# A change to a kernel

A Trainium2 kernel in raw Bass. Each change is traced through the code before it is run; then its result is given, and at the end why.

## The inputs

From the reference program:

~~~python
D_MODEL = 1024
BATCH = 1
SEQ = 512
DEPTH = 2
DEC_BATCH = 1
DEC_SEQ = 256
PAST_LEN = 128
GRID_W = 64
NORM_EPS = 1e-6
GLA_HEADS = 4
GLA_DK = 64
GLA_DV = 128
GLA_RANK = 16
GLA_GATE_NORM = 16.0
GLA_CHUNK = 64
FNET_GROUPS = 4
FNET_GW = 128
ATTN_HEADS = 8
KV_HEADS = 2
HEAD_DIM = 128
ROPE_THETA = 10000.0
Q_BLOCK = 128
FFN_HIDDEN = -(-8 * D_MODEL // (3 * 256)) * 256
AB_IN = 2 * GLA_HEADS * GLA_DK + 2 * GLA_HEADS * GLA_DV + 2 * GLA_RANK + FNET_GROUPS * FNET_GW
AB_OUT = GLA_HEADS * GLA_DV + FNET_GROUPS * FNET_GW
C_IN = (ATTN_HEADS + 2 * KV_HEADS) * HEAD_DIM
kernel_name = 'hybrid_gla_fnet_axial_gqa_encoder'
_drawn_inputs = setup_inputs
def setup_inputs(seed: int = 0) -> dict:
    key = jax.random.key(seed)
    ks = jax.random.split(key, 24)
    ne = (DEPTH + 1) // 2
    no = DEPTH // 2
    f32 = jnp.float32
    def nrm(k, shape, scale):
        return jax.random.normal(k, shape, f32) * scale
    def gain(k, shape):
        return 1.0 + 0.01 * jax.random.normal(k, shape, f32)
    return {
        'x_prompt': nrm(ks[0], (BATCH, SEQ, D_MODEL), 1.0),
        'x_sample': nrm(ks[1], (DEC_BATCH, DEC_SEQ, D_MODEL), 1.0),
        'ab_norm': gain(ks[2], (ne, D_MODEL)),
        'ab_w_in': nrm(ks[3], (ne, D_MODEL, AB_IN), D_MODEL ** -0.5),
        'gla_up_f': nrm(ks[4], (ne, GLA_RANK, GLA_HEADS * GLA_DK), GLA_RANK ** -0.5),
        'gla_bias_f': nrm(ks[5], (ne, GLA_HEADS * GLA_DK), 0.1),
        'gla_up_b': nrm(ks[6], (ne, GLA_RANK, GLA_HEADS * GLA_DK), GLA_RANK ** -0.5),
        'gla_bias_b': nrm(ks[7], (ne, GLA_HEADS * GLA_DK), 0.1),
        'gla_out_norm': gain(ks[8], (ne, GLA_DV)),
        'ab_w_out': nrm(ks[9], (ne, AB_OUT, D_MODEL), AB_OUT ** -0.5),
        'c_norm': gain(ks[10], (no, D_MODEL)),
        'c_w_in': nrm(ks[11], (no, D_MODEL, C_IN), D_MODEL ** -0.5),
        'c_q_norm': gain(ks[12], (no, HEAD_DIM)),
        'c_k_norm': gain(ks[13], (no, HEAD_DIM)),
        'c_w_out': nrm(ks[14], (no, ATTN_HEADS * HEAD_DIM, D_MODEL), (ATTN_HEADS * HEAD_DIM) ** -0.5),
        'ffn_norm': gain(ks[15], (DEPTH, D_MODEL)),
        'ffn_w_gate': nrm(ks[16], (DEPTH, D_MODEL, FFN_HIDDEN), D_MODEL ** -0.5),
        'ffn_w_up': nrm(ks[17], (DEPTH, D_MODEL, FFN_HIDDEN), D_MODEL ** -0.5),
        'ffn_w_down': nrm(ks[18], (DEPTH, FFN_HIDDEN, D_MODEL), FFN_HIDDEN ** -0.5),
    }
def setup_inputs(seed=0):
    import zlib
    import numpy as np
    out = dict(_drawn_inputs(seed))
    spreads = {}
    factors = {'ab_norm': 5.455,
     'gla_bias_f': 4.393,
     'gla_bias_b': 4.549,
     'gla_out_norm': 8.0,
     'c_norm': 8.0,
     'c_q_norm': 23.482,
     'c_k_norm': 8.0,
     'ffn_norm': 5.987}
    for name, (base, spread) in spreads.items():
        noise = np.random.default_rng([zlib.crc32(name.encode()), seed]).standard_normal(out[name].shape)
        drawn = base * np.exp(spread * noise) if base else spread * noise
        out[name] = __import__('jax').numpy.asarray(drawn.astype(out[name].dtype))
    for name, factor in factors.items():
        out[name] = (out[name] * factor).astype(out[name].dtype)
    return out
~~~

## The kernel

This version passes the check below. Parts that the changes do not touch are left out, as marked.

~~~python
from contextlib import ExitStack
import numpy as np
import concourse.bass as bass
import concourse.mybir as mybir
from concourse.alu_op_type import AluOpType as ALU
ACT = mybir.ActivationFunctionType
F32 = mybir.dt.float32
F32R = mybir.dt.float32r
AX = mybir.AxisListType
P = 128
D = 1024
KT = D // P
SEQ, DEC = 512, 256
TOK = SEQ + DEC
TT = TOK // P
# ... lines 16 to 18 left out
HEADS, DK, DV, RANK, CHUNK = 4, 64, 128, 16, 64
NCH = TOK // CHUNK
GATE_NORM = 16.0
FG, FW = 4, 128
# ... lines 23 to 36 left out
EARLY_UNITS, EARLY_KT = 3, AH - 3
C_UNITS = ([("k", j, (AH + j) * HD) for j in range(KVH)] + [("v", j, (AH + KVH + j) * HD) for j in range(KVH)]
           + [("q", j, j * HD) for j in range(AH)] + [("o", j, j * P) for j in range(EARLY_UNITS)])
QK = [(n, kind, j) for n, (kind, j, _) in enumerate(C_UNITS) if kind in "qk"]
# ... lines 41 to 47 left out
BASE, _n = {}, 0
for _name, _k in SEGMENTS:
    BASE[_name] = _n
    _n += _k
N_WEIGHTS = BASE["store"] - KT
FNET_END = BASE["ab_out"]
CHAIN = {"ab": 0, "o": 1, "ffn0": 1 + HEADS, "c": 2 + HEADS, "qk": 3 + HEADS, "ffn1": 3 + HEADS + len(QK)}
COL = {"ab": 0, "ffn0": KT, "c": 2 * KT, "ffn1": 3 * KT, "out": 4 * KT, "qn": 4 * KT + 1, "kn": 4 * KT + 2,
       "bias": 4 * KT + 3, "eps": 4 * KT + 7}
N_COL = 4 * KT + 8
SEQS = ((0, SEQ // CHUNK), (SEQ // CHUNK, NCH))
# ... lines 59 to 64 stand in the diff
    for _s, _len in ((0, SEQ), (SEQ, DEC)):
        for _q in range(_len // P):
            STEPS.append((len(ITEMS), _h, _s, _len, _q))
        ITEMS.append((_h, _s, _len))
# ... lines 69 to 75 left out
for _n, (_kind, _j, _) in enumerate(C_UNITS):
# ... lines 77 to 100 left out
def reads(n):
    return n + 1 - max(0, min(n + 1, FNET_END) - BASE["fnet"])
def trunk_kernel(nc, x_prompt, x_sample, ab_w_in, ab_w_out, c_w_in, c_w_out, w_gate, w_up, w_down,
                 columns, up_pad, tables, rope, dft, y_prompt, y_sample):
    ctx = ExitStack()
    with ctx:
        place = [-(-nc.sbuf_base // 32) * 32]
        def at(name, shape, offset, dt=F32):
            return nc.alloc_sbuf_tensor_at(name, [P, *shape], dt, offset=offset)
# ... lines 110 to 112 left out
        KB3 = TOK * 4
        x = at("x", [KT, TOK], fresh(KT * KB3))
        A = fresh(2 * KT * KB3)
        B = fresh(2 * KT * KB3)
# ... lines 117 to 127 left out
        ones = at("ones", [2], fresh(32))
# ... lines 129 to 138 left out
        pairA = at("pair_a", [KT, 2, TOK], A, F32R)
        pairB = at("pair_b", [KT, 2, TOK], B, F32R)
        T = [at(f"t{j}", [TOK], Treg + j * KB3) for j in range(6)]
# ... lines 142 to 146 left out
        v_ab = at("v_ab", [TT, HEADS * DV], B + 8 * KB3)
        r_ab = at("r_ab", [4, TOK], B + 12 * KB3)
        f_ab = at("f_ab", [FG, TOK], Dreg)
        o_ab = at("o_ab", [HEADS, TOK], Dreg + 4 * KB3)
        reset = at("reset", [2, TOK], Dreg + 8 * KB3)
        ranks = T[0]
        qpad = at("qpad", [HEADS, TOK], A)
        kintok = at("kintok", [2, TT, 2, P], A + 4 * KB3)
# ... lines 155 to 161 stand in the diff
        wave = at("wave", [2, FG, TT, 2 * FW], A, F32R)
        kpair = at("kpair", [KVH, 2, TOK], Dreg, F32R)
        v_c = at("v_c", [TT, KVH * HD], Dreg + 4 * KB3)
        v_flat = [T[5], sumsq]
        ropes = at("ropes", [2, TOK], Dreg + 6 * KB3)
        probs = [T[5], sumsq, upw]
# ... lines 168 to 170 left out
        unit_ps = ctx.enter_context(nc.psum_tensor("unit_ps", [P, 2, 2, 512], F32))
        misc_ps = ctx.enter_context(nc.psum_tensor("misc_ps", [P, 4, 512], F32))
# ... lines 173 to 176 left out
        def sem(name):
            return ctx.enter_context(nc.semaphore(name))
# ... lines 179 to 183 left out
        unit_done, unit_read = sem("unit_done"), sem("unit_read")
        h_hi, h_lo = sem("h_hi"), sem("h_lo")
        sq_ready, sq_summed, sum_zeroed = sem("sq_ready"), sem("sq_summed"), sem("sum_zeroed")
        colsum_done, root_done, inv_done = sem("colsum_done"), sem("root_done"), sem("inv_done")
        bc_done, bc_read = sem("bc_done"), sem("bc_read")
# ... lines 189 to 194 left out
        r_silu = sem("r_silu")
# ... lines 196 to 199 left out
        kv_done, kv_added, state_sum = sem("kv_done"), sem("kv_added"), sem("state_sum")
        att_done, att_masked = sem("att_done"), sem("att_masked")
        o_done, o_read = sem("o_done"), sem("o_read")
        osq_ready, o_gated = sem("osq_ready"), sem("o_gated")
        mixed_hi, mixed_lo = sem("mixed_hi"), sem("mixed_lo")
        f_hi, f_lo = sem("f_hi"), sem("f_lo")
        wave_done, wave_hi, wave_lo = sem("wave_done"), sem("wave_hi"), sem("wave_lo")
        y_done = sem("y_done")
# ... lines 208 to 215 left out
        def flip_bank(j):
            return misc_ps[:, 2, :] if j % 2 == 0 else unit_ps[:, 1, 0, :]
        values_bank = unit_ps[:, 1, 1, :]
        def keys_banks(t):
            return misc_ps[:, 2 * t:2 * t + 2, :]
        def wave_product(eng, i):
            if i < FG * HT - 1:
# ... lines 223 to 231 stand in the diff
        @block.sync
        def _(sp):
            for half in range(2):
                features = slice(half * D // 2, (half + 1) * D // 2)
                for tiles, source in ((slice(0, SEQ // P), x_prompt), (slice(SEQ // P, TT), x_sample)):
                    sp.dma_start(x_tok[:, tiles, features],
                                 source[:, features].rearrange("(m p) d -> p m d", p=P)).then_inc(x_landed[half], 16)
            def weights(w, src, kt, slot=None):
# ... lines 240 to 242 left out
                sp.dma_start(raw[:, s, 0:kt, :], src.rearrange("(k p) n -> p k n", p=P)).then_inc(weights_landed[s], 16)
# ... lines 244 to 255 left out
            for layer in range(2):
                if layer:
# ... lines 258 to 262 left out
                    for n in range(KT):
                        first = EARLY_KT if n < EARLY_UNITS else 0
                        weights(BASE["c_out"] - KT + n, c_w_out[first * P:, n * P:(n + 1) * P], KT - first)
                first = 0
# ... lines 267 to 273 left out
            for n in range(KT):
                sp.wait_ge(unit_read, reads(BASE["store"] + n))
                sl = slice(n * P, (n + 1) * P)
                sp.dma_start(y_prompt[:, sl].rearrange("(m p) d -> p m d", p=P),
                             y_tok[:, 0:SEQ // P, sl]).then_inc(y_stored, 16)
                sp.dma_start(y_sample[:, sl].rearrange("(m p) d -> p m d", p=P),
                             y_tok[:, SEQ // P:, sl]).then_inc(y_stored, 16)
            sp.wait_ge(y_stored, 32 * KT)
        @block.tensor
        def _(pe):
            def product3(out, w_hi, w_lo, m_hi, m_lo, start, stop):
# ... lines 285 to 297 stand in the diff
                                        k == 0, k == kt - 1)
                last.then_inc(unit_done, 1)
            def column_sums(g, squares):
                for m in range(TT):
                    last = pe.matmul(misc_ps[:, 0, 2 * m:2 * m + 2], squares[:, m * P:(m + 1) * P], ones[:, :],
                                     start=True, stop=True)
                last.then_inc(colsum_done, 1)
            def broadcast(g):
                pe.wait_ge(inv_done, g + 1)
                if g:
                    pe.wait_ge(bc_read, broadcasts(g) - 1)
                for m in range(TT):
# ... lines 310 to 319 stand in the diff
                if n % (KT // 2) == 0:
                    pe.wait_ge(x_landed[n // (KT // 2)], 32)
                if n >= 2:
                    pe.wait_ge(unit_read, reads(n - 2))
                for m in range(TT):
                    last = pe.transpose(unit_ps[:, n % 2, m // HT, (m % HT) * P:(m % HT + 1) * P],
                                        x_tok[:, m, n * P:(n + 1) * P], ident)
                last.then_inc(unit_done, 1)
            def turn_keys(d, t):
                pe.wait_ge(k_gated, 2 * d + t + 1)
                if d == 0 and t == 0:
                    pe.wait_ge(vT_read, HEADS)
                elif d and t == 0:
                    pe.wait_ge(state_sum, NS)
                elif d:
                    pe.wait_ge(att_masked, TT)
                for m in range(TT):
                    last = pe.transpose(keys_banks(t)[:, m // HT, (m % HT) * P:(m % HT + 1) * P],
                                        kin[:, t, m * P:(m + 1) * P], ident)
# ... lines 339 to 345 stand in the diff
                    if k == 0:
                        pe.wait_ge(z_read, 4)
                    elif k >= 2:
                        pe.wait_ge(vT_read, k - 1)
                    for m in range(TT):
                        last = pe.transpose(misc_ps[:, 2 * (k % 2) + m // HT, (m % HT) * P:(m % HT + 1) * P],
# ... lines 352 to 358 stand in the diff
                    pe.wait_ge(bc_read, 1)
                    for t in range(2):
                        dt = 2 * (j - 2) + t
# ... lines 362 to 369 left out
            def keys_values(d, i):
                c = STATES[d][i][0]
                if i >= 2:
                    pe.wait_ge(state_sum, NS * d + i - 1)
                for t in range(2):
                    for e in range(2):
                        last = pe.matmul(misc_ps[e * DK:(e + 1) * DK, i % 2, t * P:(t + 1) * P],
                                         kintok[:, t, c // 2, c % 2, e * DK:(e + 1) * DK],
# ... lines 378 to 400 stand in the diff
                    pe.wait_ge(kintok_zeroed, 2)
                for i in range(NS):
# ... lines 403 to 432 stand in the diff
                    pe.wait_ge(bc_read, CHAIN["o"] + h - 1)
                else:
                    pe.wait_ge(o_read, 2 * TT)
                for m in range(TT):
                    last = pe.matmul(unit_ps[:, h % 2, m // HT, (m % HT) * P:(m % HT + 1) * P],
                                     inv_o[:, h * TT + m:h * TT + m + 1].to_broadcast([P, P]), ident,
                                     start=True, stop=True)
                last.then_inc(bc_done, 1)
            n = BASE["fnet"]
            for i in range(FG * HT):
# ... lines 443 to 452 left out
                last.then_inc(unit_done if i == FG * HT - 1 else wave_done, 1)
            pe.wait_ge(wave_lo, FG * HT)
            for j in range(4):
                n = BASE["fnet"] + 1 + j
                pe.wait_ge(lo_split, n - KT + 1)
                for g in range(FG):
                    for kk in range(2):
                        k = 2 * j + kk
                        part, m = k // 4, k % 4
                        last = product3(misc_ps[:, g, :], wave[:, 0, g, m, part * FW:(part + 1) * FW],
                                        wave[:, 1, g, m, part * FW:(part + 1) * FW],
                                        whi[:, n % 2, 4 * kk:4 * kk + 4, :], wlo[:, n % 2, 4 * kk:4 * kk + 4, :],
                                        k == 0, k == 7)
# ... lines 466 to 506 stand in the diff
                bank = 3 if QK[i][1] == "q" else 0
                if i:
                    pe.wait_ge(rot_read, 2 * i)
                for m in range(TT):
                    last = pe.matmul(misc_ps[:, bank, 2 * m:2 * m + 2], T[1][:, m * P:(m + 1) * P], ones[:, :],
                                     start=True, stop=True)
                last.then_inc(colsum_done, 1)
            def turn(i, half):
                pe.wait_ge(qk_gain, i + 1)
                pe.wait_ge(root_done, CHAIN["qk"] + i + 1)
# ... lines 517 to 521 left out
            def attention_scores(j):
                _, h, s0, ln, qt = STEPS[j]
# ... lines 524 to 531 left out
            def flip(j):
                ln = STEPS[j][3]
# ... lines 534 to 536 left out
                elif j == 1:
                    pe.wait_ge(vT_read, HEADS + KVH)
# ... lines 539 to 541 left out
            def values(a):
                h, s0, ln = ITEMS[a]
# ... lines 544 to 551 left out
            def between(slot):
                for what, i, *half in PLAN.get(slot, ()):
                    if what == "sums":
                        head_sums(i)
                    elif what == "turn":
                        if QK[i][1] == "k" and not half[0]:
                            broadcast(CHAIN["qk"] + i)
                        turn(i, *half)
                    elif what == "scores":
                        attention_scores(i)
                    elif what == "flip":
                        flip(i)
                    elif what == "values":
                        values(i)
                    elif what == "values_turn":
                        pe.wait_ge(unit_read, reads(BASE["c"] + slot // 8 - 1))
                        if i:
                            pe.wait_ge(vT_read, HEADS + i)
                        for m in range(TT):
                            last = pe.transpose(unit_ps[:, 1, m // HT, (m % HT) * P:(m % HT + 1) * P],
                                                v_flat[i][:, m * P:(m + 1) * P], ident)
                        last.then_inc(vT_done, 1)
            pe.wait_ge(unit_read, reads(BASE["c"] - 1))
            for j, (kind, _, _) in enumerate(C_UNITS):
                n = BASE["c"] + j
                pe.wait_ge(lo_split, n - KT + 1)
                for slot in range(8):
# ... lines 579 to 581 left out
                    if j and slot == 4:
                        pe.wait_ge(unit_read, reads(n - 1))
                    kt = EARLY_KT if kind == "o" else KT
                    moving = pairB if kind == "o" else pairA
                    for k in range(kt * (slot % 4) // 4, kt * (slot % 4 + 1) // 4):
                        if kind == "o":
                            pe.wait_ge(pv_lo, 2 * (k + 1))
                        if j == 0:
                            pe.wait_ge(h_lo, 2 * KT + k + 1)
                        tokens = slice(half * HALF, (half + 1) * HALF)
                        last = product3(unit_ps[:, 0, half, 0:HALF], whi[:, n % 2, k, :], wlo[:, n % 2, k, :],
                                        moving[:, k, 0, tokens], moving[:, k, 1, tokens], k == 0, k == kt - 1)
# ... lines 594 to 600 stand in the diff
            pe.wait_ge(pv_lo, len(ITEMS))
            for j in range(KT):
                n = BASE["c_out"] + j
                first = EARLY_KT if j < EARLY_UNITS else 0
                linear(n, n % 2, pairB[:, first:, :, :], KT - first, (pv_lo, len(ITEMS), reads(n - 2 + (j == 0))))
            ffn(1, CHAIN["ffn1"], 3, pairA, pairB)
            for f in range(KT):
                n = BASE["store"] + f
                pe.wait_ge(unit_read, max(reads(n - 2), reads(BASE["store"] - KT + f)))
# ... lines 610 to 614 left out
        def _(act):
# ... lines 616 to 618 left out
            def split_hi(w, slot=None, turn=None):
# ... lines 620 to 623 left out
                act.activation(whi[:, s, :, :], raw[:, s, :, :], ACT.Copy).then_inc(hi_split, 1)
# ... lines 625 to 630 left out
            def finish(f, n_read, r, gain, pair, tile, odd):
                if not isinstance(f, int) or f >= 2:
                    act.wait_ge(sq_summed, f - 1)
                act.wait_ge(unit_read, n_read)
# ... lines 635 to 637 left out
                act.activation(T[2 + odd][:, :], x[:, tile, :], ACT.Square).then_inc(sq_ready, 1)
# ... lines 639 to 657 left out
            def keys_turned(d, t):
                act.wait_ge(kT_done, 2 * d + t + 1)
                for b in range(2):
                    for e in range(2):
                        rows = slice(e * CHUNK, (e + 1) * CHUNK)
                        last = act.activation(kintok[rows, t, b * HT:(b + 1) * HT, e, :],
                                              keys_banks(t)[rows, b, 0:HALF].rearrange("p (m k) -> p m k", m=HT), ACT.Copy)
                last.then_inc(kT_read, 1)
# ... lines 666 to 671 left out
            for j, (kind, k, _) in enumerate(AB_UNITS):
# ... lines 673 to 691 left out
                if kind == "r":
                    act.wait_ge(unit_read, reads(n))
                    act.activation(r_ab[:, k, :], r_ab[:, k, :], ACT.Silu).then_inc(r_silu, 1)
            def group_hi(g):
                if g >= 2:
                    act.wait_ge(wave_done, HT * (g - 1))
                act.activation(fpair[g % 2][:, 0, :], f_ab[:, g, :], ACT.Copy).then_inc(f_hi, 1)
            act.wait_ge(unit_done, BASE["fnet"])
            for t in range(2):
                keys_turned(0, t)
            decays(2)
            for m in range(TT):
# ... lines 704 to 722 stand in the diff
            for i in range(FG * HT):
                g, m = i // HT, 2 * (i % HT)
                wave_product(act, i)
                act.activation(wave[:, 0, g, m:m + 2, :], misc_ps[:, i % 4, :].rearrange("p (m n) -> p m n", m=2),
                               ACT.Copy).then_inc(wave_hi, 1)
                if i % HT == HT - 1 and g + 2 < FG:
# ... lines 729 to 743 stand in the diff
                    for s in range(KT - 2):
                        ahead(n0 + s)
                    return
                with act.Fori(0, KT // 2) as i:
                    for s in range(2):
                        ahead_loop(n0, s, i)
                        if r is not None:
                            finish(KT * r + s + 2 * i, reads(n0 + s) + 2 * i, r, gain, pair, s + 2 * i, s)
            def ffn(layer, g, acts, nxt):
                root_of(g, D)
                done = FT * layer
                for c, tiles in enumerate(CHUNKS):
                    n0 = BASE[f"gate_up{layer}{c}"]
                    with act.Fori(0, tiles) as i:
                        ahead_loop(n0, 0, i)
                        act.wait_ge(unit_read, reads(n0) + 2 * i)
                        act.activation(T[0][:, :], T[0][:, :], ACT.Silu).then_inc(silu_done, 1)
                        ahead_loop(n0, 1, i)
                        act.wait_ge(prod_done, done + 1 + i)
                        act.activation(acts[:, i, 0, :], T[1][:, :], ACT.Copy).then_inc(act_hi, 1)
# ... lines 764 to 767 left out
            def head_evacuate(i, n):
                if i:
                    act.wait_ge(qk_sum, i)
                act.activation(T[1][:, :], T[0][:, :], ACT.Square).then_inc(qk_sq, 1)
# ... lines 772 to 775 left out
                act.activation(T[2 + i % 2][:, :], T[0][:, :], ACT.Copy, scale=cols[:, col:col + 1]).then_inc(qk_gain, 1)
# ... lines 777 to 783 left out
            def head_hi(i):
# ... lines 785 to 788 left out
                pair = kpair[:, QK[i][2]] if QK[i][1] == "k" else pairB[:, QK[i][2]]
                act.activation(pair[:, 0, :], T[4][:, :], ACT.Copy).then_inc(qk_hi, 1)
            def exponentials(j):
                _, h, s0, ln, qt = STEPS[j]
# ... lines 793 to 798 left out
            def flipped(j):
                a, _, _, ln, qt = STEPS[j]
# ... lines 801 to 805 left out
            def result_hi(a):
                h, s0, ln = ITEMS[a]
# ... lines 808 to 833 left out
        def _(dve):
# ... lines 835 to 856 left out
            def trunk_norm(g):
                inverse(g)
                dve.wait_ge(bc_done, broadcasts(g))
                dve.tensor_copy(rstd[:, :, :], misc_ps[:, 1:3, 0:HALF]).then_inc(bc_read, 1)
                dve.wait_ge(bc_read, broadcasts(g))
# ... lines 862 to 878 left out
            for j, (kind, k, _) in enumerate(AB_UNITS):
# ... lines 880 to 883 left out
                elif kind == "q":
                    dve.scalar_tensor_tensor(two(q_ab[:, k, :]), ups(n), DK ** -0.5, rstd[:, :, :], ALU.mult,
                                             ALU.mult).then_inc(unit_read, 1)
                elif kind == "v":
                    if k >= 2:
                        dve.wait_ge(vT_done, k - 1)
                    dve.tensor_tensor(two(T[1 + k % 2][:, :]), ups(n), rstd[:, :, :], ALU.mult).then_inc(unit_read, 1)
                else:
                    out = {"k": k_ab, "r": r_ab, "f": f_ab}[kind]
                    dve.tensor_tensor(two(out[:, k, :]), ups(n), rstd[:, :, :], ALU.mult).then_inc(unit_read, 1)
                ahead(n)
                if j in (2, 3):
                    d = j - 2
                    for dt in (2 * d, 2 * d + 1):
                        dve.wait_ge(z_done, dt + 1)
                        bank = 2 * (dt % 2)
                        dve.tensor_scalar(two(gcum[:, dt, :]), misc_ps[:, bank:bank + 2, 0:HALF],
                                          cols[:, COL["bias"] + dt:COL["bias"] + dt + 1], None, ALU.add).then_inc(z_read, 1)
                    for dt in (2 * d, 2 * d + 1):
# ... lines 903 to 909 left out
                        dve.tensor_tensor_scan(gcum[:, dt, ::step], reset[:, d, ::step], T[5][:, ::step], 0.0, ALU.mult,
                                               ALU.add).then_inc(gate_summed, 1)
# ... lines 912 to 918 left out
            def next_state(d, i):
                c, nxt, first = STATES[d][i]
                dve.wait_ge(kv_done, NS * d + i + 1)
                kv = misc_ps[:, i % 2, 0:2 * P].rearrange("p (t e) -> p t e", t=2)
                decay = dec[:, 2 * d:2 * d + 2, c].unsqueeze(2).to_broadcast([P, 2, P])
                if not first:
                    dve.wait_ge(state_sum, NS * d + i)
                    dve.tensor_tensor(kv_sum[:, :, :], kv, state[:, c, :, :], ALU.add).then_inc(kv_added, 1)
# ... lines 927 to 940 stand in the diff
                dve.wait_ge(f_hi, g + 1)
                dve.tensor_tensor(fpair[g % 2][:, 1, :], f_ab[:, g, :], fpair[g % 2][:, 0, :].bitcast(F32),
                                  ALU.subtract).then_inc(f_lo, 1)
# ... lines 944 to 949 stand in the diff
                        queries(0)
                        queries(1)
                    next_state(d, i)
                    if d and i < 2:
# ... lines 954 to 970 stand in the diff
            def head_out(h):
                t = T[3 + h % 2]
                dve.wait_ge(bc_done, CHAIN["o"] + h + 1)
                dve.tensor_tensor(two(t[:, :]), two(o_ab[:, h, :]), unit_ps[:, h % 2, :, 0:HALF],
                                  ALU.mult).then_inc(bc_read, 1)
                dve.wait_ge(mixed_hi, h + 1)
                dve.tensor_tensor(pairB[:, h, 1, :], t[:, :], pairB[:, h, 0, :].bitcast(F32),
                                  ALU.subtract).then_inc(mixed_lo, 1)
            dve.wait_ge(o_gated, TT)
            for i in range(FG * HT):
                g, m = i // HT, 2 * (i % HT)
                dve.wait_ge(wave_hi, i + 1)
                dve.tensor_tensor(wave[:, 1, g, m:m + 2, :], misc_ps[:, i % 4, :].rearrange("p (m n) -> p m n", m=2),
                                  wave[:, 0, g, m:m + 2, :].bitcast(F32), ALU.subtract).then_inc(wave_lo, 1)
                if i % HT == HT - 1 and g + 2 < FG:
# ... lines 986 to 999 stand in the diff
                dve.wait_ge(unit_read, reads(n0 - 1))
                def add(n, slot, tile):
                    dve.wait_ge(unit_done, n + 1)
                    dve.tensor_tensor(two(x[:, tile, :]), unit_ps[:, slot, :, 0:HALF], two(x[:, tile, :]),
                                      ALU.add).then_inc(unit_read, 1)
                if seg == "down12":
                    for s in range(KT):
                        add(n0 + s, (n0 + s) % 2, s)
                        ahead(n0 + s)
                    return
                with dve.Fori(0, KT // 2) as i:
                    for s in range(2):
                        add(n0 + s + 2 * i, (n0 + s) % 2, s + 2 * i)
                        ahead_loop(n0, s, i)
                        if r is not None:
                            gain_lo(KT * r + s + 2 * i, gain, pair, s + 2 * i)
            def ffn(layer, g, nxt):
                trunk_norm(g)
                done = FT * layer
                for c, tiles in enumerate(CHUNKS):
                    n0 = BASE[f"gate_up{layer}{c}"]
                    def gate_up(i, earlier=True):
                        dve.wait_ge(unit_done, n0 + 1 + 2 * i)
                        if earlier:
                            dve.wait_ge(prod_done, done + i)
                        dve.tensor_tensor(two(T[0][:, :]), ups(n0), rstd[:, :, :], ALU.mult).then_inc(unit_read, 1)
                        ahead_loop(n0, 0, i)
                        dve.wait_ge(unit_done, n0 + 2 + 2 * i)
                        if earlier:
                            dve.wait_ge(act_lo, done + i)
                        dve.tensor_tensor(two(T[1][:, :]), ups(n0 + 1), rstd[:, :, :], ALU.mult).then_inc(unit_read, 1)
                        ahead_loop(n0, 1, i)
# ... lines 1032 to 1071 left out
            def largest(j):
                _, h, s0, ln, qt = STEPS[j]
# ... lines 1074 to 1080 left out
            def normalized(j):
                ln = STEPS[j][3]
# ... lines 1083 to 1087 left out
            def result_lo(a):
                h, s0, ln = ITEMS[a]
# ... lines 1090 to 1122 left out
        def _(pool):
# ... lines 1124 to 1162 left out
            def ffn(layer):
                done = FT * layer
                for c, tiles in enumerate(CHUNKS):
                    n0 = BASE[f"gate_up{layer}{c}"]
# ... lines 1167 to 1180 left out
            for i, (_, kind, k) in enumerate(QK):
                pair = kpair[:, k] if kind == "k" else pairB[:, k]
# ... lines 1183 to 1226 left out
    both = (np.concatenate([c, -s]) / np.sqrt(SEQ * FW)).reshape(8, P, SEQ)
# ... lines 1228 to 1230 left out
    both = (np.concatenate([c, -s]) / np.sqrt(DEC * FW)).reshape(4, P, DEC)
    out[5] = np.concatenate(list(both), axis=1)
    return out.astype(np.float32)
def kernel(x_prompt, x_sample, ab_norm, ab_w_in, gla_up_f, gla_bias_f, gla_up_b, gla_bias_b, gla_out_norm, ab_w_out,
# ... lines 1235 to 1237 left out
    def tiles(v):
# ... lines 1239 to 1262 left out
~~~

## The check

Each version is built for the chip and then run in the instruction-level simulator with its race detector on. The run must end, and the outputs must be finite and agree with the reference within bounds. A version can fail by a data race, a semaphore race, a deadlock, NaN or inf, wrong values, a read of memory that it has not written, or a refusal by the build. The simulator fills memory that was never written with NaN and refuses most reads of bytes that still belong to an earlier tile.

## Change 1, to the kernel above

~~~diff
--- before.py
+++ after.py
@@ -59,6 +59,9 @@
 STATES = ([(c, c + 1, c == a) for a, b in SEQS for c in range(a, b - 1)],
           [(c, c - 1, c == b - 1) for a, b in SEQS for c in range(b - 1, a, -1)])
 NS = len(STATES[0])
+ORDER = [[(m, 1 + max(i for i, (_, nxt, _) in enumerate(STATES[d]) if nxt // 2 == m)) for m in tiles]
+         for d, tiles in enumerate(((0, 1, 2, 3, 4, 5), (3, 2, 1, 0, 5, 4)))]
+assert TT == 6 and SEQ == 4 * P
 FIRSTS = ({a for a, _ in SEQS}, {b - 1 for _, b in SEQS})
 STEPS, ITEMS, LAST_STEP = [], [], []
 for _h in range(AH):
@@ -155,7 +158,7 @@
         state = at("state", [NCH, 2, P], A + 8 * KB3)
         kin = at("kin", [2, TOK], Dreg + 8 * KB3)
         probs_ab = T[0:3] + [at(f"masked{j}", [HEADS * P], A + 12 * KB3 + j * HEADS * P * 4) for j in range(3)]
-        o_sq = at("o_sq", [HEADS, TOK], A + 4 * KB3)
+        o_sq = at("o_sq", [3, HEADS, P], A + 14 * KB3)
         kv_sum = at("kv_sum", [2, P], upw_at)
         decayed = [T[3], T[5]]
         fpair = [at("fpair0", [2, TOK], Dreg + 8 * KB3, F32R), at("fpair1", [2, TOK], Treg, F32R)]
@@ -223,9 +226,13 @@
                 eng.wait_ge(wave_done, i + 1)
             else:
                 eng.wait_ge(unit_done, BASE["fnet"] + 1)
+        def sample_bank(g):
+            return unit_ps[:, 0, g // 2, (g % 2) * DEC:(g % 2 + 1) * DEC]
         def token_product(eng, part, g):
-            if g < FG - 1:
-                eng.wait_ge(y_done, (FG - 1) * part + g + 1)
+            if part and g < 2:
+                eng.wait_ge(y_done, FG - 1 + 2)
+            elif not part and g < FG - 1:
+                eng.wait_ge(y_done, g + 1)
             else:
                 eng.wait_ge(unit_done, BASE["fnet"] + 5 + part)
         block = ctx.enter_context(nc.Block())
@@ -285,13 +292,16 @@
                 pe.matmul(out, w_hi, m_hi, start=start, stop=False)
                 pe.matmul(out, w_hi, m_lo, start=False, stop=False)
                 return pe.matmul(out, w_lo, m_hi, start=False, stop=stop)
-            def linear(n, slot, pair, kt, waits, middle=None):
+            def linear(n, slot, pair, kt, waits, middle=None, ready=None):
                 pe.wait_ge(lo_split, n - KT + 1)
                 pe.wait_ge(unit_read, waits[2])
-                pe.wait_ge(waits[0], waits[1] - 1)
+                if not ready:
+                    pe.wait_ge(waits[0], waits[1] - 1)
                 for k in range(kt):
-                    if k == kt - 1:
-                        pe.wait_ge(waits[0], waits[1])
+                    if k == kt - 1 and middle:
+                        middle()
+                    if ready or k == kt - 1:
+                        pe.wait_ge(waits[0], ready[k] if ready else waits[1])
                     for h in range(2):
                         last = product3(unit_ps[:, slot, h, 0:HALF], whi[:, slot, k, :], wlo[:, slot, k, :],
                                         pair[:, k, 0, h * HALF:(h + 1) * HALF], pair[:, k, 1, h * HALF:(h + 1) * HALF],
@@ -310,10 +320,9 @@
                     last = pe.matmul(misc_ps[:, 1 + m // HT, (m % HT) * P:(m % HT + 1) * P],
                                      inv[:, g % 2, m:m + 1].to_broadcast([P, P]), ident, start=True, stop=True)
                 last.then_inc(bc_done, 1)
-            def trunk_norm(g, r):
+            def trunk_sums(g, r):
                 pe.wait_ge(sq_summed, KT * (r + 1))
                 column_sums(g, sumsq)
-                broadcast(g)
             pe.wait_ge(ident_landed, 16)
             pe.wait_ge(const_ready, 1)
             for n in range(KT):
@@ -339,7 +348,11 @@
                 last.then_inc(kT_done, 1)
             for j, (kind, _, _) in enumerate(AB_UNITS):
                 n = BASE["ab"] + j
-                linear(n, n % 2, pairA, KT, (h_lo, KT, reads(n - 2)))
+                if j == 0:
+                    linear(n, n % 2, pairA, KT, (h_lo, KT, reads(n - 2)),
+                           lambda: trunk_sums(CHAIN["ab"], 0), range(1, KT + 1))
+                else:
+                    linear(n, n % 2, pairA, KT, (h_lo, KT, reads(n - 2)))
                 if AB_UNITS[j - 1][0] == "v":
                     k = AB_UNITS[j - 1][1]
                     pe.wait_ge(unit_read, reads(n - 1))
@@ -352,7 +365,7 @@
                                             T[1 + k % 2][:, m * P:(m + 1) * P], ident)
                     last.then_inc(vT_done, 1)
                 if j == 0:
-                    trunk_norm(CHAIN["ab"], 0)
+                    broadcast(CHAIN["ab"])
                 if j in (2, 3):
                     pe.wait_ge(unit_read, reads(BASE["ab"]))
                     pe.wait_ge(up_landed, 16)
@@ -378,23 +391,49 @@
                                          v_ab[:, c // 2, (2 * t + e) * DV:(2 * t + e + 1) * DV],
                                          start=True, stop=True)
                 last.then_inc(kv_done, 1)
-            def chunk_scores(d, m):
+            def chunk_scores(d, r):
+                m = ORDER[d][r][0]
                 pe.wait_ge(q_gated, 2 * d + 2)
                 pe.wait_ge(qpad_zeroed, 2)
-                if m >= 2:
-                    pe.wait_ge(att_masked, TT * d + m - 1)
+                if r >= 2:
+                    pe.wait_ge(att_masked, TT * d + r - 1)
                 for h in range(HEADS):
-                    last = pe.matmul(misc_ps[:, 2 + m % 2, h * P:(h + 1) * P], kin[:, h // 2, m * P:(m + 1) * P],
+                    last = pe.matmul(misc_ps[:, 2 + r % 2, h * P:(h + 1) * P], kin[:, h // 2, m * P:(m + 1) * P],
                                      qpad[:, h, m * P:(m + 1) * P], start=True, stop=True)
                 last.then_inc(att_done, 1)
-            def head_column_sums(m):
-                pe.wait_ge(osq_ready, m + 1)
+            def head_column_sums(r):
+                m = ORDER[1][r][0]
+                pe.wait_ge(osq_ready, r + 1)
                 for h in range(HEADS):
                     at_column = 2 * (h * TT + m)
-                    last = pe.matmul(unit_ps[:, 1, 0, at_column:at_column + 2], o_sq[:, h, m * P:(m + 1) * P], ones[:, :],
+                    last = pe.matmul(unit_ps[:, 1, 0, at_column:at_column + 2], o_sq[:, r % 3, h, :], ones[:, :],
                                      start=True, stop=True)
-                if m == TT - 1:
+                if r == TT - 1:
                     last.then_inc(colsum_done, HEADS)
+            def tile_output(d, r):
+                m, states = ORDER[d][r]
+                pe.wait_ge(att_masked, TT * d + r + 1)
+                pe.wait_ge(state_sum, NS * d + states)
+                if d or r >= 2:
+                    pe.wait_ge(o_read, TT * d + r - 1)
+                else:
+                    pe.wait_ge(unit_read, reads(BASE["fnet"] - 1))
+                inter = [c for c in (2 * m, 2 * m + 1) if c not in FIRSTS[d]]
+                for t in range(2):
+                    for h in (2 * t, 2 * t + 1):
+                        last = pe.matmul(unit_ps[:, 0, r % 2, h * P:(h + 1) * P], v_ab[:, m, h * DV:(h + 1) * DV],
+                                         probs_ab[r][:, h * P:(h + 1) * P], start=h == 0, stop=h == HEADS - 1 and not inter)
+                    for c in inter:
+                        o = (c % 2) * CHUNK
+                        out = unit_ps[:, 0, r % 2, :].rearrange("p (h i) -> p h i", h=HEADS)
+                        last = pe.matmul(out[:, 2 * t:2 * t + 2, o:o + CHUNK], state[:, c, t, :],
+                                         qpad[:, 2 * t:2 * t + 2, c * CHUNK:(c + 1) * CHUNK],
+                                         start=False, stop=t == 1 and c == inter[-1])
+                last.then_inc(o_done, 1)
+                if d == 0 and r in (3, 5):
+                    turn_keys(1, (r - 3) // 2)
+                if d and r >= 2:
+                    head_column_sums(r - 2)
             for d in range(2):
                 pe.wait_ge(kT_read, 2 * d + 2)
                 if d == 0:
@@ -403,30 +442,12 @@
                     keys_values(d, i)
                     if 0 <= i - 2 < TT:
                         chunk_scores(d, i - 2)
-                pe.wait_ge(state_sum, NS * (d + 1))
-                for m in range(TT):
-                    pe.wait_ge(att_masked, TT * d + m + 1)
-                    if d or m >= 2:
-                        pe.wait_ge(o_read, TT * d + m - 1)
-                    else:
-                        pe.wait_ge(unit_read, reads(BASE["fnet"] - 1))
-                    inter = [c for c in (2 * m, 2 * m + 1) if c not in FIRSTS[d]]
-                    for t in range(2):
-                        for h in (2 * t, 2 * t + 1):
-                            last = pe.matmul(unit_ps[:, 0, m % 2, h * P:(h + 1) * P], v_ab[:, m, h * DV:(h + 1) * DV],
-                                             probs_ab[m][:, h * P:(h + 1) * P], start=h == 0, stop=h == HEADS - 1 and not inter)
-                        for c in inter:
-                            o = (c % 2) * CHUNK
-                            out = unit_ps[:, 0, m % 2, :].rearrange("p (h i) -> p h i", h=HEADS)
-                            last = pe.matmul(out[:, 2 * t:2 * t + 2, o:o + CHUNK], state[:, c, t, :],
-                                             qpad[:, 2 * t:2 * t + 2, c * CHUNK:(c + 1) * CHUNK],
-                                             start=False, stop=t == 1 and c == inter[-1])
-                    last.then_inc(o_done, 1)
-                    if d == 0 and m in (1, 3):
-                        turn_keys(1, m // 2)
-                    if d and m:
-                        head_column_sums(m - 1)
-            head_column_sums(TT - 1)
+                    if i >= 3 and i % 2:
+                        tile_output(d, (i - 3) // 2)
+                for r in (TT - 2, TT - 1):
+                    tile_output(d, r)
+            for r in (TT - 2, TT - 1):
+                head_column_sums(r)
             def broadcast_head(h):
                 pe.wait_ge(inv_done, CHAIN["o"] + HEADS)
                 if h >= 2:
@@ -466,41 +487,48 @@
                     if j == 3 and g < FG - 1:
                         last.then_inc(y_done, 1)
                 last.then_inc(unit_done, 1)
-                broadcast_head(j)
+                for h in ((0, 1), (2,), (3,), ())[j]:
+                    broadcast_head(h)
             n = BASE["fnet"] + 5
             pe.wait_ge(lo_split, n - KT + 1)
+            pe.wait_ge(bc_read, CHAIN["o"] + HEADS - 1)
             for g in range(FG):
-                pe.wait_ge(mixed_lo, HEADS + g + 1)
                 for k in range(4):
                     part, m = k // 2, SEQ // P + k % 2
-                    last = product3(misc_ps[:, g, 0:DEC], wave[:, 0, g, m, part * FW:(part + 1) * FW],
+                    last = product3(sample_bank(g), wave[:, 0, g, m, part * FW:(part + 1) * FW],
                                     wave[:, 1, g, m, part * FW:(part + 1) * FW],
                                     whi[:, n % 2, 2 * k:2 * k + 2, :], wlo[:, n % 2, 2 * k:2 * k + 2, :],
                                     k == 0, k == 3)
                 if g < FG - 1:
                     last.then_inc(y_done, 1)
             last.then_inc(unit_done, 1)
-            def out_projection(seg, pair, ready, count, kt):
+            def out_projection(seg, pair, ready, count, kt, first=0):
                 n0 = BASE[seg]
-                with pe.Fori(0, KT // 2) as i:
+                with pe.Fori(first, KT // 2) as i:
                     for s in range(2):
                         linear(n0 + s + 2 * i, (n0 + s) % 2, pair, kt, (ready, count, reads(n0 + s - 2) + 2 * i))
             def ffn(layer, g, r, pair, acts):
                 done = FT * layer
                 for c, tiles in enumerate(CHUNKS):
                     n0 = BASE[f"gate_up{layer}{c}"]
-                    def gate_up(i, between=None):
+                    def gate_up(i, first=False):
                         for s in range(2):
                             linear(n0 + s + 2 * i, (n0 + s) % 2, pair, KT,
-                                   (h_lo, KT * (r + 1), reads(n0 + s - 2) + 2 * i))
-                            if s == 0 and between:
-                                between()
-                    gate_up(0, (lambda: trunk_norm(g, r)) if c == 0 else None)
+                                   (h_lo, KT * (r + 1), reads(n0 + s - 2) + 2 * i),
+                                   (lambda: trunk_sums(g, r)) if first and s == 0 else None)
+                            if s == 0 and first:
+                                broadcast(g)
+                    gate_up(0, c == 0)
                     with pe.Fori(1, tiles) as i:
                         gate_up(i)
                     done += tiles
                     out_projection(f"down{layer}{c}", acts, act_lo, done, tiles)
-            out_projection("ab_out", pairB, mixed_lo, HEADS + 2 * FG, KT)
+            n = BASE["ab_out"]
+            whole = HEADS + 2 * FG
+            linear(n, n % 2, pairB, KT, (mixed_lo, whole, reads(n - 2)), None,
+                   [*range(1, HEADS + 1), *range(HEADS + FG + 1, whole + 1)])
+            linear(n + 1, (n + 1) % 2, pairB, KT, (mixed_lo, whole, reads(n - 1)))
+            out_projection("ab_out", pairB, mixed_lo, whole, KT, 1)
             ffn(0, CHAIN["ffn0"], 1, pairA, pairB)
             def head_sums(i):
                 pe.wait_ge(qk_sq, i + 1)
@@ -594,7 +622,9 @@
                     if slot % 4 == 3:
                         last.then_inc(unit_done if half else half_done, 1)
                     if j == 0 and slot == 4:
-                        trunk_norm(CHAIN["c"], 2)
+                        trunk_sums(CHAIN["c"], 2)
+                    if j == 0 and slot == 5:
+                        broadcast(CHAIN["c"])
                     between(8 * j + slot)
             for slot in range(8 * len(C_UNITS), SLOTS):
                 between(slot)
@@ -704,19 +734,19 @@
                 act.wait_ge(o_done, m + 1)
                 act.activation(o_ab[:, :, m * P:(m + 1) * P], unit_ps[:, 0, m % 2, :].rearrange("p (h i) -> p h i", h=HEADS),
                                ACT.Copy).then_inc(o_read, 1)
-                if m == 0:
+                if m == 1:
                     decays(3)
-                elif m in (2, 4):
-                    keys_turned(1, m // 2 - 1)
-            for m in range(TT):
-                if m == 1:
+                elif m >= 4:
+                    keys_turned(1, m - 4)
+            for r, (m, _) in enumerate(ORDER[1]):
+                if r == 2:
                     act.wait_ge(att_done, 2 * TT)
                     group_hi(0)
-                elif m == 3:
+                elif r == 3:
                     act.wait_ge(o_done, TT + 2)
                     group_hi(1)
-                act.wait_ge(o_read, TT + m + 1)
-                act.activation(o_sq[:, :, m * P:(m + 1) * P], o_ab[:, :, m * P:(m + 1) * P], ACT.Square).then_inc(osq_ready, 1)
+                act.wait_ge(o_read, TT + r + 1)
+                act.activation(o_sq[:, r % 3, :, :], o_ab[:, :, m * P:(m + 1) * P], ACT.Square).then_inc(osq_ready, 1)
             act.wait_ge(colsum_done, CHAIN["o"] + HEADS)
             act.activation(root_o[:, :], unit_ps[:, 1, 0, 0:2 * HEADS * TT:2], ACT.Sqrt, scale=1.0 / DV,
                            bias=cols[:, COL["eps"]:COL["eps"] + 1]).then_inc(root_done, HEADS)
@@ -729,15 +759,16 @@
                     group_hi(g + 2)
             for j in range(5):
                 ahead(BASE["fnet"] + j)
-                if j:
-                    act.wait_ge(bc_read, CHAIN["o"] + j)
-                    act.activation(pairB[:, j - 1, 0, :], T[3 + (j - 1) % 2][:, :], ACT.Copy).then_inc(mixed_hi, 1)
+                for h in ((), (0, 1), (2,), (3,), ())[j]:
+                    act.wait_ge(bc_read, CHAIN["o"] + h + 1)
+                    act.activation(pairB[:, h, 0, :], T[3 + h % 2][:, :], ACT.Copy).then_inc(mixed_hi, 1)
             for part, (s0, ln) in enumerate(((0, SEQ), (SEQ, DEC))):
                 if part:
                     ahead(BASE["fnet"] + 5)
                 for g in range(FG):
                     token_product(act, part, g)
-                    act.activation(pairB[:, HEADS + g, 0, s0:s0 + ln], misc_ps[:, g, 0:ln], ACT.Copy).then_inc(mixed_hi, 1)
+                    act.activation(pairB[:, HEADS + g, 0, s0:s0 + ln], sample_bank(g) if part else misc_ps[:, g, :],
+                                   ACT.Copy).then_inc(mixed_hi, 1)
             def out_projection(seg, r=None, gain=None, pair=None):
                 n0 = BASE[seg]
                 if seg == "down12":
@@ -927,14 +958,24 @@
                     dve.wait_ge(kv_added, sum(not f for _, _, f in (STATES[0] + STATES[1])[0:NS * d + i + 1]))
                     kv = kv_sum[:, :, :]
                 dve.tensor_tensor(state[:, nxt, :, :], kv, decay, ALU.mult).then_inc(state_sum, 1)
-            def masked(d, m):
-                dve.wait_ge(att_done, TT * d + m + 1)
-                dve.tensor_tensor(probs_ab[m][:, 0:HEADS * P].rearrange("p (h i) -> p h i", h=HEADS),
-                                  misc_ps[:, 2 + m % 2, :].rearrange("p (h i) -> p h i", h=HEADS),
+            def masked(d, r):
+                dve.wait_ge(att_done, TT * d + r + 1)
+                dve.tensor_tensor(probs_ab[r][:, 0:HEADS * P].rearrange("p (h i) -> p h i", h=HEADS),
+                                  misc_ps[:, 2 + r % 2, :].rearrange("p (h i) -> p h i", h=HEADS),
                                   mask[:, d, :].unsqueeze(1).to_broadcast([P, HEADS, P]), ALU.mult).then_inc(att_masked, 1)
-            def gate_output(m):
+            def both_directions(r):
+                m = ORDER[1][r][0]
                 o = o_ab[:, :, m * P:(m + 1) * P]
-                dve.wait_ge(osq_ready, m + 1)
+                dve.wait_ge(o_done, TT + r + 1)
+                dve.wait_ge(o_read, TT)
+                dve.tensor_tensor(o, unit_ps[:, 0, r % 2, :].rearrange("p (h i) -> p h i", h=HEADS), o,
+                                  ALU.add).then_inc(o_read, 1)
+                if r:
+                    gate_output(r - 1)
+            def gate_output(r):
+                m = ORDER[1][r][0]
+                o = o_ab[:, :, m * P:(m + 1) * P]
+                dve.wait_ge(osq_ready, r + 1)
                 dve.scalar_tensor_tensor(o, o, cols[:, COL["out"]:COL["out"] + 1], r_ab[:, :, m * P:(m + 1) * P],
                                          ALU.mult, ALU.mult).then_inc(o_gated, 1)
             def group_lo(g):
@@ -944,6 +985,7 @@
             for d in range(2):
                 if d:
                     dve.wait_ge(o_done, TT)
+                    dve.wait_ge(r_silu, 4)
                 dve.wait_ge(decay_ready, 2 * d + 2)
                 for i in range(NS):
                     if d == 0 and i == 0:
@@ -954,17 +996,12 @@
                         queries(2 + i)
                     if 0 <= i - 2 < TT:
                         masked(d, i - 2)
-            dve.wait_ge(r_silu, 4)
-            for m in range(TT):
-                o = o_ab[:, :, m * P:(m + 1) * P]
-                dve.wait_ge(o_done, TT + m + 1)
-                dve.wait_ge(o_read, TT)
-                dve.tensor_tensor(o, unit_ps[:, 0, m % 2, :].rearrange("p (h i) -> p h i", h=HEADS), o,
-                                  ALU.add).then_inc(o_read, 1)
-                if m:
-                    gate_output(m - 1)
-                if m in (2, 4):
-                    group_lo(m // 2 - 1)
+                    if d and i >= 5 and i % 2:
+                        both_directions((i - 5) // 2)
+            for r in (3, 4, 5):
+                both_directions(r)
+                if r >= 4:
+                    group_lo(r - 4)
             gate_output(TT - 1)
             dve.wait_ge(root_done, CHAIN["o"] + HEADS)
             dve.reciprocal(inv_o[:, :], root_o[:, :]).then_inc(inv_done, HEADS)
@@ -986,14 +1023,14 @@
                     group_lo(g + 2)
             for j in range(5):
                 ahead(BASE["fnet"] + j)
-                if j:
-                    head_out(j - 1)
+                for h in ((), (0, 1), (2,), (3,), ())[j]:
+                    head_out(h)
             for part, (s0, ln) in enumerate(((0, SEQ), (SEQ, DEC))):
                 if part:
                     ahead(BASE["fnet"] + 5)
                 for g in range(FG):
                     dve.wait_ge(mixed_hi, HEADS + FG * part + g + 1)
-                    dve.tensor_tensor(pairB[:, HEADS + g, 1, s0:s0 + ln], misc_ps[:, g, 0:ln],
+                    dve.tensor_tensor(pairB[:, HEADS + g, 1, s0:s0 + ln], sample_bank(g) if part else misc_ps[:, g, :],
                                       pairB[:, HEADS + g, 0, s0:s0 + ln].bitcast(F32), ALU.subtract).then_inc(mixed_lo, 1)
             def out_projection(seg, r=None, gain=None, pair=None):
                 n0 = BASE[seg]
~~~

### Trace

1. Hunks in order.
   - `ORDER`: tile order and state counts per direction.
   - `o_sq`: shrinks to three slots and moves to A+14·KB3.
   - `sample_bank`: puts the sample product in `unit_ps[:, 0]`; `token_product` gets new `y_done` waits.
   - `linear`: gains `ready` and now calls `middle`.
   - `trunk_norm` on PE: split into `trunk_sums` and `broadcast`.
   - AB unit 0: uses both.
   - `chunk_scores`, `head_column_sums`, `tile_output`: indexed by r and run inside the state loop.
   - Head broadcasts: scheduled (0,1),(2),(3). The sample product drops its `mixed_lo` wait and gains a `bc_read` wait.
   - `ab_out`: first two units peeled.
   - ACT and DVE: matching orders (`decays(3)`, `keys_turned`, `o_sq`, `both_directions`, `group_lo`, heads).

2. `ORDER`. NS = 7+3 = 10. Forward, nxt is 1..7 then 9..11, so the counts are 1,3,5,7,8,10 for tiles 0..5. Backward, nxt is 6..0 then 10,9,8, so tiles 3,2,1,0,5,4 get 1,3,5,7,8,10. Every non-first chunk of a tile is written by then. `tile_output` takes v, q and state by m, and probs and bank by r; `chunk_scores` and `masked` use the same r. Consistent.

3. Space of `o_sq`: 3·4·128·4 = 6144 bytes = 2 KB3, at A+14..16. `state` is 12288 bytes at 8..12, the masked buffers 3·2048 at 12..14, `kintok` 4..8, `qpad` 0..4. Disjoint. `wave` covers all of A, but its lo half is written by DVE only after `root_done`, behind all column sums. The buffers on lines 142 to 146 are left out.

4. Forward loop on PE: outputs r=0,1,2,3 at i=3,5,7,9, then 4,5. At i=3, `att_masked` ≥ 1 comes from DVE's `masked(0,0)` at i=2. At i=7, r=2 needs `o_read` ≥ 1 from ACT. After r=3, `turn_keys(1,0)` waits `state_sum` ≥ 10; `keys_values(0,9)` is already issued, so DVE reaches it. ACT runs `decays(3)` after m=1, whose copy needs `o_done` 2. At m=4 it waits `o_done` 5 and `kT_done` 3, both reachable because r=4 needs `o_read` 3 only. r=5 needs `o_read` 4, given at m=3. `turn_keys(1,1)` follows r=5. No cycle on the printed lines; Pool's `k_gated` waits and the body of `decays` are left out.

5. Does DVE overwrite forward state, q or probs early? It holds at `dve.wait_ge(o_done, TT)` before direction 1, so all forward outputs have read them. PE enters with `kT_read` ≥ 4, so misc banks 0..3 are free.

6. Backward loop. PE r=0 at i=3 (`o_read` ≥ 5), r=1 at i=5 (≥ 6), r=2 at i=7 (≥ 7), r=3 at i=9 (≥ 8). DVE `both_directions(0)` at i=5 needs `o_done` 7, issued at PE i=3. At i=7 it needs `o_done` 8, then `gate_output(0)` needs `osq_ready` 1, which ACT gives after `o_read` 7. At i=9, `o_done` 9 comes from PE i=7, and `osq_ready` 2 is given before ACT's stop. ACT r=2 stops for `att_done` 12, issued at PE i=7 before r=2's output; its DVE feed `att_masked` 10 is `masked(1,3)` at i=5, placed before `both_directions(0)`. Ends: r=3,4,5 run after the loop with `o_done` 10..12. No cycle.

7. Slot reuse of `o_sq`: ACT r=3 rewrites slot 0 after `o_read` ≥ 10. That increment follows `o_done` 10, of r=3's output, issued after `head_column_sums(0)`. The Trainium skill says matmuls start and complete in program order, so the read is over. r=4 and r=5 follow likewise with sums 1 and 2.

8. `fpair`. Half 0 overlaps `kin`, closed by `att_done` 12. Half 1 is T[0],T[1] = probs r=0,1, closed by `o_done` TT+2 = 8. `group_lo(0)` and `(1)` wait `f_hi` 1 and 2, both ahead of `osq_ready` 4. `o_read` has two producers, but DVE increments only after `o_read` ≥ TT, so counts up to 6 are ACT's alone.

9. `linear` with `middle`. Sums go to misc bank 0 while the group is open in unit_ps: different banks, so no has_written bits are touched. `sq_summed` 8 (or 16, 32) needs ACT and Pool work on x already produced. `broadcast` follows the unit, as DVE's `trunk_norm` expects. In "c" the broadcast after slot 5 still precedes the end of the second half.

10. Heads. PE j=0 broadcasts heads 0,1; DVE takes them after `ahead(fnet+1)`, which needs only that unit. `broadcast_head(2)` waits `bc_read` 2 and `(3)` waits 3, given by `head_out(0)` and `(1)`. T[3] reuse by head 2 follows `mixed_hi` 1, already waited. No cycle with `lo_split`: `ahead(fnet+2)` precedes `head_out(2)`.

11. Sample product. `bc_read` ≥ 1+4-1 = 4 means head 2's unit_ps[:,0] is read. Two groups share a bank, but g=0 is complete before g=1's start clears the bits. ACT starts on g=0 at `y_done` 5 = 3+2, when g=1 is done too, so PE is out of the bank; g=2,3 wait for `unit_done`.
    Do ACT and DVE read one bank together? ACT copies g=1 while DVE subtracts g=0, both in `unit_ps[:,0,0]`, with nothing between them. The Trainium skill's PSUM page counts ACT against VectorE reads of one bank and quadrant as a collision on silicon. Both are reads, so no bytes race; the check's text does not say whether read pairs count. This stays open.

12. `ab_out`. `ready` is [1,2,3,4,9,10,11,12]: heads, then each sample g at 8+g+1. Eight entries, right. Which bank does unit n use? AB width 2080 gives 16 full units and one for the ranks, so fnet is 8+17 = 25 if BASE["ab"] is KT, and ab_out = 31, slot 1. It does not touch the sample banks, but head 3's broadcast sat in slot 1. `reads(29)` = 25 does not cover that. `lo_split` for n=31 comes from `ahead(fnet+4)`, the split body being left out; on DVE that call stands after `head_out(3)`, whose second instruction waits `mixed_hi` 4, which ACT gives only after `bc_read` 5. Closed if that split is DVE's.
    Unit n+1 writes slot 0, the sample banks, after PE already waited `mixed_lo` 12. Closed.

13. `out_projection(..., 1)`: i=1, s=0 waits reads(29)+2 = 27, stricter than the 26 needed; unit n+1 is already issued, so it is met. At i=3 it is 31, also met.

14. Weighing. No deadlock, stale read or wrong index was found. The riskiest access is the first `ab_out` unit writing slot 1 with `mixed_lo` at 1; the `lo_split` wait behind `head_out(3)` closes it. What remains is the ACT and DVE read pair in one bank of step 11, possible as a bank conflict. The forecast is a pass, with that as the chief doubt.

Verdict before the run: it passes the check (chance of passing: 68 in 100).

### Result

The version failed with a data race.

~~~text
PsumBankConflict: PSUM bank conflict (core 0): DVE READ(unit_ps) and the earlier Activation READ(unit_ps) both use PSUM bank 0, partitions 0-31, and nothing orders them: the earlier instruction is Activation instruction #132 and engine DVE is only synchronized with Activation instructions through #131.
Prior Instruction I-6637 : ACT Activation wait:S[y_done]>=5 out=[dt.float32r@pair_b_68_set+8192:[[12288, 128], [1, 256]]] in=[dt.float32@unit_ps_set+256:[[2048, 128], [1, 256]], 0, 1, 0] func=ActivationFunctionType.Copy  update:S[mixed_hi]++1
Current Instruction I-8076 : DVE TensorTensor wait:S[mixed_hi]>=9 out=[dt.float32r@pair_b_68_set+7424:[[12288, 128], [1, 256]]] in=[dt.float32@unit_ps_set:[[2048, 128], [1, 256]], dt.float32@pair_b_68_set+6656:[[12288, 128], [1, 256]]] op=AluOpType.subtract  update:S[mixed_lo]++1
~~~

## Trying a fix

Step 11 found this pair: I-8076 is DVE's g=0 subtract at `mixed_hi` 9; I-6637, Activation #132 at `unit_ps` +256, is g=1's copy. Read pairs count. DVE must wait for both copies of its bank; separate banks would take slot 1, which `ab_out` writes.

~~~diff
--- before.py
+++ after.py
@@ -1030,5 +1030,5 @@
                     ahead(BASE["fnet"] + 5)
                 for g in range(FG):
-                    dve.wait_ge(mixed_hi, HEADS + FG * part + g + 1)
+                    dve.wait_ge(mixed_hi, HEADS + FG * part + (g // 2 * 2 + 1 if part else g) + 1)
                     dve.tensor_tensor(pairB[:, HEADS + g, 1, s0:s0 + ln], sample_bank(g) if part else misc_ps[:, g, :],
                                       pairB[:, HEADS + g, 0, s0:s0 + ln].bitcast(F32), ALU.subtract).then_inc(mixed_lo, 1)
~~~

For the sample part the waits become 10, 10, 12, 12, so ACT has left a bank before DVE enters it and never returns to it in this part. ACT's four copies wait only on PE's sample product, so no cycle forms; `mixed_lo` still reaches 12. The prompt part keeps one bank per g. The remaining doubt is a later fault that this one hid, chiefly at the first `ab_out` unit, where the placing of `lo_split` rests on left-out lines. Chance of passing: 87 in 100.

The patched version passed the check.

The run bears out the cause, and the patch cures it by order: DVE enters each sample bank after both of ACT's copies. It gives up the overlap of the g=0 and g=2 subtracts with ACT's next copy. "DVE must wait for both copies" is too strong: ACT's second copy could wait for `mixed_lo` 9 instead, and its fourth for 11. Nor must separate banks take slot 1: before the change `misc_ps[:, g, 0:DEC]` gave each group its own bank, with the `mixed_lo` wait on PE that the change drops. The doubt about `lo_split` rested on left-out lines. The patched version was not run on a chip.

## Why change 1 failed

PSUM accesses by ScalarE and VectorE have to be kept apart by bank and quadrant, disjoint columns and read pairs included: so the Trainium skill's PSUM page. Before the change each group had its own bank, `misc_ps[:, g, 0:ln]`, so a count for one copy was enough. On a chip, overlapping reads raise the error by that page's measurements, and mostly return wrong data.

The trace in hindsight. Step 11 found the pair, then left it open because "the check's text does not say whether read pairs count", and set it aside with "no bytes race". That remark looked for an overlap of bytes, while the rule cited in the same step goes by bank and quadrant, reads included.

The printed waits settled the rest: the count that DVE waited for at g=0 was complete once that group's copy was done, and neither `y_done` nor `unit_done` orders ACT's next copy against DVE's read. The finding should have closed as a failure; step 14 instead ranked an unordered pair as the "chief doubt" below a pass. It also called the first `ab_out` unit the riskiest access, although the pair was the one that it had left unordered.

The trace did not mention that g=2 and g=3 repeat the fault in `unit_ps[:, 0, 1, :]`; the patched version orders these too. The counts of step 2 hold; those of step 13 hold if the left-out segment table is as step 12 assumes.

To carry over. When a change packs two results into one PSUM bank, check every pair of accesses by two different engines, TensorE's writes included, by bank and quadrant, reads against reads too. For each pair some wait must put one access after the other, in either direction; a count that releases one half does not by itself order the accesses to the other half.
